# A change to a kernel

A Trainium2 kernel in Tile. Each change is traced through the code before it is run; then its result is given, and at the end why.

## The inputs

From the reference program:

~~~python
D_MODEL = 1024
BATCH = 1
SEQ = 256
DEPTH = 2
GRID_W = 64
CTX_LEN = 256
ROPE_THETA = 10000.0
NORM_EPS = 1e-6
SUBLN_EPS = 1e-5
LN_EPS = 1e-5
Q_BLOCK = 128
A_GROUPS = 8
A_WIDTH = D_MODEL // 2
A_GROUP_DIM = A_WIDTH // A_GROUPS
A_CHUNK = 128
B_HEADS = 4
B_HEAD_DIM = 64
B_V_DIM = 2 * B_HEAD_DIM
B_WIDTH = B_HEADS * B_V_DIM
B_QK = B_HEADS * 2 * B_HEAD_DIM
EVEN_IN = 3 * A_WIDTH + 2 * B_QK + 2 * B_WIDTH
EVEN_MIX = A_WIDTH + B_WIDTH
EVEN_SPLITS = (A_WIDTH, 2 * A_WIDTH, 3 * A_WIDTH, 3 * A_WIDTH + B_QK,
               3 * A_WIDTH + 2 * B_QK, 3 * A_WIDTH + 2 * B_QK + B_WIDTH)
C_HEADS = 8
C_NOPE = 128
C_ROPE = 64
C_V = 128
C_Q_RANK = 256
C_KV_RANK = 128
C_WIDTH = C_HEADS * C_V
ODD_IN = C_Q_RANK + C_KV_RANK + C_ROPE + C_WIDTH
ODD_SPLITS = (C_Q_RANK, C_Q_RANK + C_KV_RANK, C_Q_RANK + C_KV_RANK + C_ROPE)
N_EVEN = (DEPTH + 1) // 2
N_ODD = DEPTH // 2
F32 = jnp.float32
HEAD_DIM = 64
HEADS_A = 8
HEADS_B = 8
HEADS_C = 8
WIDTH = HEADS_A * HEAD_DIM
def setup_inputs(seed=0):
    out = dict(first_inputs(seed))
    for name, value in second_inputs(seed + 1).items():
        if name != "x":
            out[name + "_2"] = value
    return out
def setup_inputs(seed=0):
    import zlib
    import numpy as np
    out = dict(_drawn_inputs(seed))
    spreads = {}
    factors = {'norm_w': 8.0,
     'ada_b': 5.768,
     'a_bs': 8.0,
     'a_ln_w': 8.0,
     'a_ln_b': 8.0,
     'b_lq1': 8.0,
     'b_lk1': 4.053,
     'b_lq2': 189.136,
     'b_lk2': 8.0,
     'b_subln_w': 8.0,
     'c_q_norm_w': 8.0,
     'c_wq_b': 2.697,
     'c_kv_norm_w': 8.0,
     'final_w': 2.702,
     'norm_gain_2': 4.118,
     'forget_bias_2': 2.866}
    for name, (base, spread) in spreads.items():
        noise = np.random.default_rng([zlib.crc32(name.encode()), seed]).standard_normal(out[name].shape)
        drawn = base * np.exp(spread * noise) if base else spread * noise
        out[name] = __import__('jax').numpy.asarray(drawn.astype(out[name].dtype))
    for name, factor in factors.items():
        out[name] = (out[name] * factor).astype(out[name].dtype)
    return out
~~~

## The kernel

This version passes the check below. Parts that the changes do not touch are left out, as marked.

~~~python
import math
from collections import deque
from contextlib import ExitStack
import numpy as np
import concourse.bass as bass
import concourse.tile as tile
from concourse import mybir
from concourse._compat import with_exitstack
import concourse._compat as _compat
def _warn_once_fixed(msg, *args, **kwargs):
    kwargs.pop("level", None)
    pass
_compat.warn_once_per_call_stack = _warn_once_fixed
_compat.log.warn_once_per_call_stack = _warn_once_fixed
try:
    import concourse.bass as _b
    _b.log.warn_once_per_call_stack = _warn_once_fixed
except Exception:
    pass
FT = mybir.dt.float32
FR = mybir.dt.float32r
AF = mybir.ActivationFunctionType
OP = mybir.AluOpType
AX = mybir.AxisListType
D = 1024
S = 256
NT = S // 128
KD = D // 128
BIG = 1e30
LOW = -2e38
GONE = -3e38
TOPK = 64
def _units(w):
    k, n = w.shape
    return w.reshape(k // 256, 2, 128, n // 512, 512).transpose(3, 0, 2, 1, 4).reshape(n // 512, k // 256, 128, 1024)
def _unit1(w):
    k, n = w.shape
    return w.reshape(k // 256, 2, 128, n).transpose(0, 2, 1, 3).reshape(k // 256, 128, 2 * n)
def _fcol(v):
    return v.reshape(-1, 128).T
def _consts():
# ... lines 42 to 57 left out
    sin2 = np.concatenate([-np.sin(a2), np.sin(a2)], axis=1).astype(f32)
    def tok(t):
        return t.reshape(NT, 128, -1).transpose(1, 0, 2).reshape(128, -1)
    big = np.concatenate([np.eye(128, dtype=f32), cmask, ctri, up, tok(cosl), tok(sinl), tok(cos2), tok(sin2)], axis=1)
    sel = np.tile(np.eye(2, dtype=f32), (2, 1))
    return big, sel
def _layout(i):
# ... lines 65 to 74 left out
    o["ada1"] = np.concatenate([_units(i["ada_w"][0][:, 2 * D:]), _units(i["ada_w"][1])])
    o["ew_in"] = _units(i["even_w_in"][0])
    o["a_ws"] = i["a_ws"][0].transpose(2, 0, 1)
    o["rows"] = np.concatenate([i["a_ln_w"][0], i["a_ln_b"][0], i["b_subln_w"][0], i["b_lq1"][0], i["b_lk1"][0],
                                i["b_lq2"][0], i["b_lk2"][0], i["c_q_norm_w"][0], i["c_kv_norm_w"][0]])
    o["rows2"] = np.concatenate([i["final_w"], i["norm_gain_2"][0], i["norm_gain_2"][1], i["final_gain_2"]]).reshape(4, D)
    o["fb"] = i["forget_bias_2"]
    o["ew_out"] = _units(i["even_w_out"][0])
    ow = i["odd_w_in"][0]
    o["ow_in"] = _unit1(ow[:, :448])
    o["ow_z"] = _units(ow[:, 448:])
    wq = i["c_wq_b"][0].reshape(256, 8, 192)
    o["wq"] = _units(np.concatenate([wq[:, :, :128].reshape(256, 1024), wq[:, :, 128:].reshape(256, 512)], axis=1))
    wkv = i["c_wkv_b"][0].reshape(128, 8, 2, 128)
    o["wk"] = wkv[:, :, 0, :].transpose(2, 1, 0).reshape(128, 2, 512).transpose(1, 0, 2)
    o["wv"] = wkv[:, :, 1, :].reshape(128, 2, 512).transpose(1, 0, 2)
    o["ow_out"] = _units(i["odd_w_out"][0])
    w2 = i["w_in_2"]
    o["w2"] = np.stack([_units(np.concatenate([w2[l][:, :6656], w2[l][:, 6736:]], axis=1)) for l in range(2)])
    o["w2m"] = np.stack([_unit1(w2[l][:, 6656:6736]) for l in range(2)])
    o["wb"] = np.stack([np.stack([_units(i["w_branch_2"][l, n]) for n in range(3)]) for l in range(2)])
    o["wo2"] = np.stack([_units(i["w_out_2"][l]) for l in range(2)])
    o["const"], o["sel"] = _consts()
    return {k: np.ascontiguousarray(v) for k, v in o.items()}
@with_exitstack
def kernel_body(ctx: ExitStack, tc: tile.TileContext, A, out):
    nc = tc.nc
    v_, s_, g_, pe = nc.vector, nc.scalar, nc.gpsimd, nc.tensor
    def pool(name, bufs, space=None):
        kw = {"space": space} if space is not None else {}
        return ctx.enter_context(tc.tile_pool(name=name, bufs=bufs, **kw))
    cst = pool("cst", 1)
    wp = pool("wp", 4)
    e8 = pool("e8", 8)
    xp = pool("xp", 1)
    wk = pool("wk", 1)
    sm = pool("sm", 4)
    dr = pool("dr", 2, bass.MemoryType.DRAM)
    pm = pool("pm", 3, bass.MemoryType.PSUM)
    pS = pool("ps", 2, bass.MemoryType.PSUM)
    pT = pool("pt", 2, bass.MemoryType.PSUM)
    pO = pool("po", 1, bass.MemoryType.PSUM)
    NHL = 12
    nbuf = {"t1": 6, "t2": 7, "t4": 4, "t8": 8, "a4": 2}
    def T(tag, shape, name="t", dt=FT):
        return (e8 if tag == "t8" else wk).tile(shape, dt, tag=tag, bufs=nbuf[tag], name=name)
    def bc(ap, shape):
        return ap.to_broadcast(shape)
    def tt(eng, o, a, b, op):
        eng.tensor_tensor(o, a, b, op=op)
    def split(src, shape, hi, lo):
        s_.copy(hi, src)
        tt(v_, lo, src, hi.bitcast(FT), OP.subtract)
    def load_unit(ap, n=1024, lo_eng=None, parts=2):
        raw = wp.tile([128, 1024], FT, tag="raw", bufs=4)
        nc.sync.dma_start(raw[:, :n], ap)
        out = []
        m = n // parts
        for c in range(parts):
            hi = wp.tile([128, 512], FR, tag="hi", bufs=NHL, name="hi")
            lo = wp.tile([128, 512], FR, tag="lo", bufs=NHL, name="lo")
            src = raw[:, c * m:(c + 1) * m]
            s_.copy(hi[:, :m], src)
            tt(lo_eng or v_, lo[:, :m], src, hi[:, :m].bitcast(FT), OP.subtract)
            out.append((hi, lo))
        return out
    main, bg, bg2 = [], deque(), []
    rate = [1]
    AHEAD = 4
    def stage(loads, fn, r=None):
        main.append((loads, fn, r))
    def pump(n=None):
        if bg2:
            next(bg2[0], None)
        for _ in range(rate[0] if n is None else n):
            while bg:
                try:
                    next(bg[0])
                    break
                except StopIteration:
                    bg.popleft()
    deferred = []
    def later(fn):
        deferred.append(fn)
    def flush():
        while deferred:
            deferred.pop(0)()
    def drain():
        flush()
        while bg:
            pump(1)
    def run_main(pre=()):
        pre = list(pre)
        for i, (loads, fn, r) in enumerate(main):
            units = pre + [ld() for ld in loads[len(pre):]]
            pre = [ld() for ld in main[i + 1][0][:AHEAD]] if i + 1 < len(main) else []
            if r is not None:
                rate[0] = r
            fn(units)
    def loads(ap, n=1024):
        return [(lambda u=u: load_unit(ap[u], n)) for u in range(ap.shape[0])]
    def mm3(o, lh, ll, rh, rl, first, last):
        pe.matmul(o, lh, rh, start=first, stop=False)
        pe.matmul(o, lh, rl, start=False, stop=False)
        pe.matmul(o, ll, rh, start=False, stop=last)
    def pcopy(o, a, i):
        if i % 2:
            v_.tensor_copy(o, a)
        else:
            s_.copy(o, a)
    def proj_tok(units, n, xts, evac, c0=0, n1=None):
        n1 = n if n1 is None else n1
        for xh, xl, t0, t in xts:
            ps = pm.tile([128, 512], FT, tag="mm")
            o = ps[:, :n1 - c0]
            nk = 2 * len(units)
            for k in range(nk):
                hi, lo = units[k // 2][k % 2]
                mm3(o, xh[:, k, t0:t0 + 128], xl[:, k, t0:t0 + 128], hi[:, c0:n1], lo[:, c0:n1],
                    k == 0, k == nk - 1)
            flush()
            evac(t, o)
            pump()
    def proj_feat(units, xh, xl, evac, c=0):
        nk = 2 * len(units)
        for cb in range(4):
            ps = pm.tile([128, 512], FT, tag="mm")
            o = ps[:, :S]
            for k in range(nk):
                hi, lo = units[k // 2][k % 2]
                b = cb * 128
                mm3(o, hi[:, b:b + 128], lo[:, b:b + 128], xh[:, k, :], xl[:, k, :], k == 0, k == nk - 1)
            flush()
            evac(c * 4 + cb, o)
            pump()
    cs = cst.tile([128, 384 + 128 + 256 + 256 + 64], FT, name="cs")
    ident = cst.tile([128, 128], FT, name="ident")
    sel = cst.tile([4, 2], FT, name="sel")
    cols = cst.tile([128, 16 + 48 + 8], FT, name="cols")
    cc = cst.tile([128, 8, 2], FT, name="cc")
    nrm = cst.tile([128, 384], FT, name="nrm")
    lrow = T("t2", [128, 384], "lrow")
    ln = T("t4", [128, 1024], "ln")
    s_.dma_start(cc, A["cc"])
    s_.dma_start(ident, A["const"][:, 0:128])
    s_.dma_start(sel, A["sel"])
    s_.dma_start(cols, A["cols"])
    start_units = {}
    def ld0(j):
        start_units["a", j] = [load_unit(A["ada0"][j, u], lo_eng=(g_, v_)[u]) for u in range(2)]
    def ldw(u):
        start_units["w", u] = load_unit(A["ew_in"][1, u])
    h = {nm: T("t8", [128, NT, D], "h_" + nm) for nm in ("x", "ctx")}
    nc.sync.dma_start(h["x"][:, 0, :], A["x"][0])
    ld0(0)
    for nm, t in (("x", 1), ("ctx", 0), ("ctx", 1)):
        nc.sync.dma_start(h[nm][:, t, :], A[nm][t])
    cmask = cs[:, 0:384]
    ctri = cs[:, 384:512]
    up = cs[:, 512:768]
    ones = cst.tile([128, 128], FR, name="ones")
# ... lines 236 to 241 left out
    mhalf = cst.tile([128, 8], FT, name="mhalf")
    v_.memset(mhalf, -0.5)
    def rsqrt_mean(ssq, n, width, eps):
        ms = sm.tile([128, 8], FT, tag="ms")
        v_.tensor_scalar(ms[:, :n], ssq, 1.0 / width, eps, op0=OP.mult, op1=OP.add)
        r = sm.tile([128, 8], FT, tag="rs")
        tt(g_, r[:, :n], ms[:, :n], mhalf[:, :n], OP.pow)
        return r
    def junk():
        return wk.tile([128, 512], mybir.dt.bfloat16, tag="junk", bufs=1, name="junk")
    def sumsq(src, n):
        ssq = sm.tile([128, 1], FT, tag="ssq")
        s_.activation(junk()[:, :n], src, AF.Square, accum_out=ssq)
        return ssq
    ssqs = {}
    def half_ssq(key, c, src):
        if c == 0:
            ssqs[key] = sm.tile([128, 2], FT, tag="ssqh", bufs=6, name="ssqh")
        s_.activation(junk()[:, :512], src, AF.Square, accum_out=ssqs[key][:, c:c + 1])
    def rsqrt_halves(q, eps):
        ms = sm.tile([128, 1], FT, tag="msh", name="msh")
        v_.tensor_scalar(ms, q[:, 0:1], q[:, 1:2], 1.0 / D, op0=OP.add, op1=OP.mult)
        v_.tensor_scalar(ms, ms, eps, None, op0=OP.add)
        r = sm.tile([128, 1], FT, tag="rsh", name="rsh")
        tt(g_, r, ms, mhalf[:, 0:1], OP.pow)
        return r
    ccs = cst.tile([128, 8, 2], FT, name="ccs")
# ... lines 269 to 271 left out
    c4 = cst.tile([128, 8, 4], FR, name="c4")
    v_.tensor_copy(c4[:, :, 0:2], ccs)
    tt(v_, c4[:, :, 2:4], ccs, c4[:, :, 0:2].bitcast(FT), OP.subtract)
    mod = [cst.tile([128, 8, 2, 2], FT, name=f"mod{l}") for l in range(2)]
    gate = [None, None]
    def mod_write(l, k, p2):
        m = mod[l][:, k]
        for i in range(2):
            b = 16 + 24 * l + 8 * i + k
            v_.tensor_scalar(m[:, i, :], p2[:, i, :], cols[:, b:b + 1], None, op0=OP.add)
        v_.tensor_scalar(m[:, 1, :], m[:, 1, :], 1.0, cols[:, l * 8 + k:l * 8 + k + 1], op0=OP.add, op1=OP.mult)
    def ada_block(j):
        units = start_units.pop(("a", j))
        ps = pT.tile([128, 512], FT, tag="pt", name="ps_ada")
# ... lines 286 to 292 left out
        p2 = pO.tile([128, 2, 2], FT, tag="o")
# ... lines 294 to 296 left out
    gcol = [cst.tile([128, 8, 2 - l], FT, name=f"gcol{l}") for l in range(2)]
    DVE_C = ()
    def ada_sums():
        due = None
        for l, c in ((0, 4), (0, 5), (1, 0), (1, 2), (1, 1), (1, 3), (1, 4), (1, 5)):
            nq = 1 if (l == 1 and c > 3) else 2
            acc = T("a4", [128, 2, 512], "acc")
            for u in range(4):
                w = wp.tile([128, 1024], FT, tag="raw", bufs=4, name="adaw")
                nc.sync.dma_start(w, A["ada1"][c + (2 if l else -4), u])
                for k in range(2):
                    if c in DVE_C and u + k > 0:
                        for q in range(nq):
                            v_.scalar_tensor_tensor(acc[:, q, :], w[:, k * 512:(k + 1) * 512],
                                                    ccs[:, 2 * u + k, q:q + 1], acc[:, q, :], op0=OP.mult, op1=OP.add)
                        continue
                    p = acc if u + k == 0 else T("t4", [128, 2, 512], "adap")
                    for q in range(nq):
                        s_.mul(p[:, q, :], w[:, k * 512:(k + 1) * 512], ccs[:, 2 * u + k, q:q + 1])
                    if p is not acc:
                        tt(g_, acc[:, :nq, :], acc[:, :nq, :], p[:, :nq, :], OP.add)
                if u == 3 and due is not None:
                    ada_end(*due)
                    due = None
                yield
            due = (l, c, nq, acc)
        yield
        ada_end(*due)
    def ada_end(l, c, nq, acc):
        red = sm.tile([128, 4, 2], FT, tag="red", bufs=1)
        for q in range(nq):
            pt = pT.tile([128, 4, 128], FT, tag="pt")
# ... lines 329 to 332 left out
        for j in range(4):
            b = 16 + 24 * l + 8 * i + k0 + j
            dst = mod[l][:, k0 + j, i, :] if c < 4 else gcol[l][:, k0 + j, :]
            v_.tensor_scalar(dst, red[:, j, :nq], cols[:, b:b + 1], None, op0=OP.add)
            if i == 1:
                v_.tensor_scalar(dst, dst, 1.0, cols[:, l * 8 + k0 + j:l * 8 + k0 + j + 1], op0=OP.add, op1=OP.mult)
    def make_gate(l):
        gate[l] = T("t8", [128, 2 - l, D], f"gate{l}")
        for q in range(2 - l):
            for c in range(2):
                dg = T("t2", [128, 4, 128], "dg")
                tt(v_, dg, bc(ident[:, None, :], [128, 4, 128]),
                   bc(gcol[l][:, c * 4:(c + 1) * 4, q:q + 1], [128, 4, 128]), OP.mult)
                dh, dl = (T("t2", [128, 512], "dgs", FR) for _ in range(2))
                df = dg.rearrange("p a b -> p (a b)")
                s_.copy(dh, df)
                tt(v_, dl, df, dh.bitcast(FT), OP.subtract)
                p2 = pm.tile([128, 512], FT, tag="mm")
                pe.matmul(p2, ones, dh, start=True, stop=False)
                pe.matmul(p2, ones, dl, start=False, stop=True)
                pcopy(gate[l][:, q, c * 512:(c + 1) * 512], p2, c)
    def norm_rows(src):
        for c in range(2):
            half_ssq("in", c, src[:, c * 512:(c + 1) * 512])
        r = rsqrt_halves(ssqs.pop("in"), 1e-6)
        xs = T("t4", [128, D], "xs")
        v_.tensor_scalar(xs, src, r, None, op0=OP.mult)
        return xs
    def modulate(src, k, l, q, X, sl):
        n = sl.stop - sl.start
        a, b = mod[l][:, k, 1, q:q + 1], mod[l][:, k, 0, q:q + 1]
        f = T("t1", [128, 256], "f")
        v_.tensor_scalar(f[:, :n], src, a, b, op0=OP.mult, op1=OP.add)
        s_.copy(X[0][:, k, sl], f[:, :n])
        tt(v_, X[1][:, k, sl], f[:, :n], X[0][:, k, sl].bitcast(FT), OP.subtract)
    def x_pair(nm, main=True):
        if main:
            return [xp.tile([128, KD, S], FR, tag=f"x{i}", name=f"x{i}_{nm}") for i in range(2)]
        return [T("t8", [128, KD, S], f"x{i}_{nm}", FR) for i in range(2)]
    def transpose_rows(xs, c):
        ps = pT.tile([128, 4, 128], FT, tag="pt")
        for j in range(4):
            pe.transpose(ps[:, j, :], xs[:, c * 512 + j * 128:c * 512 + (j + 1) * 128], ident)
        return ps
    raw_t = {nm: T("t8", [128, KD, S], "raw_" + nm) for nm in ("x", "ctx")}
    ld0(1)
    ldw(0)
    for nm in ("x", "ctx"):
        for t in range(NT):
            xs = norm_rows(h[nm][:, t, :])
            for c in range(2):
                ps = transpose_rows(xs, c)
                pcopy(raw_t[nm][:, c * 4:(c + 1) * 4, t * 128:(t + 1) * 128], ps, c)
    XL, XC = x_pair("l"), x_pair("c", False)
    xt4 = [(XL[0], XL[1], 0, 0), (XL[0], XL[1], 128, 1), (XC[0], XC[1], 0, 2), (XC[0], XC[1], 128, 3)]
    vn = T("t8", [128, 4, 512], "vn")
    ug = T("t8", [128, 4, 512], "ug")
    def ev_v(t, ps):
        s1 = sm.tile([128, 1], FT, tag="s1")
        s_.activation(vn[:, t, :], ps, AF.Gelu, accum_out=s1)
        mu = sm.tile([128, 1], FT, tag="mu")
        v_.tensor_scalar(mu, s1, 1.0 / 512, None, op0=OP.mult)
        v_.tensor_scalar(vn[:, t, :], vn[:, t, :], mu, None, op0=OP.subtract)
        ssq = sumsq(vn[:, t, :], 512)
        r = rsqrt_mean(ssq, 1, 512, 1e-5)
        v_.scalar_tensor_tensor(vn[:, t, :], vn[:, t, :], r[:, 0:1], ln_w, op0=OP.mult, op1=OP.mult)
        tt(v_, vn[:, t, :], vn[:, t, :], ln_b, OP.add)
    ps4 = [pm.tile([128, 512], FT, tag="mm", name=f"ps{t}") for t in range(3)]
    ps4.append(pS.tile([128, 512], FT, tag="s", name="ps3"))
    for j in range(KD):
        if j + 2 < KD:
            ld0(j + 2)
        if j % 2 == 1 and j < KD - 1:
            ldw((j + 1) // 2)
        ada_block(j)
        for q, (nm, X) in enumerate((("x", XL), ("ctx", XC))):
            modulate(raw_t[nm][:, j, :], j, 0, q, X, slice(0, S))
        hi, lo = start_units["w", j // 2][j % 2]
        for xh, xl, t0, t in xt4:
            mm3(ps4[t], xh[:, j, t0:t0 + 128], xl[:, j, t0:t0 + 128], hi, lo, j == 0, j == KD - 1)
    nc.sync.dma_start(ln, A["rows"][0:1024].partition_broadcast(128))
    nc.sync.dma_start(lrow, A["rows"][1024:1408].partition_broadcast(128))
    nc.sync.dma_start(nrm, A["rows"][1408:1792].partition_broadcast(128))
    nc.sync.dma_start(cs, A["const"][:, 128:])
    v_.tensor_copy(ones, cs[:, 640:768])
    def first(units):
        for t in range(4):
            ev_v(t, ps4[t])
    stage([], first)
    def ev_u(t, ps):
        s_.activation(ug[:, t, :], ps, AF.Gelu)
    def tok(n, xts, evac, **kw):
        return lambda units: proj_tok(units, n, xts, evac, **kw)
    stage(loads(A["ew_in"][0]), tok(512, xt4, ev_u))
    lam = cst.tile([128, 4], FT, name="lam")
    sub4 = cst.tile([128, 128], FT, name="sub4")
    lam_init = 0.8 - 0.6 * math.exp(-0.3 * 0)
    def make_lam(units):
        lj = T("t1", [128, 2, 64], "lj")
        for m in range(2):
            b = 128 + 128 * m
            tt(v_, lj[:, m, :], lrow[:, b:b + 64], lrow[:, b + 64:b + 128], OP.mult)
        v_.tensor_reduce(lam[:, 0:2], lj, axis=AX.X, op=OP.add)
        s_.activation(lam[:, 0:2], lam[:, 0:2], AF.Exp)
        tt(v_, lam[:, 2:3], lam[:, 0:1], lam[:, 1:2], OP.subtract)
        v_.tensor_scalar(lam[:, 2:3], lam[:, 2:3], lam_init, None, op0=OP.add)
        v_.tensor_scalar(sub4, subln, 0.5 * (1.0 - lam_init), None, op0=OP.mult)
        bg2.append(ada_sums())
    stage([], make_lam)
    def rope64(dst, src, t, nh):
        n = nh * 64
        tmp = T("t2", [128, 512], "ropet")
        tt(v_, dst.rearrange("p (h d) -> p h d", d=64), src.rearrange("p (h d) -> p h d", d=64),
           bc(cosl[:, t, None, :], [128, nh, 64]), OP.mult)
        s5 = src.rearrange("p (h g a j) -> p h g a j", g=2, a=2, j=16)
        t5 = tmp[:, :n].rearrange("p (h g a j) -> p h g a j", g=2, a=2, j=16)
        sn = sinl[:, t, :].rearrange("p (g a j) -> p g a j", g=2, a=2)
        for a in range(2):
            tt(v_, t5[:, :, :, a, :], s5[:, :, :, 1 - a, :], bc(sn[:, None, :, a, :], [128, nh, 2, 16]), OP.mult)
        tt(v_, dst, dst, tmp[:, :n], OP.add)
    L0 = {}
    def ev_qk(nm, sc):
        def f(t, ps):
            if t == 0:
                L0[nm] = T("t8", [128, 4, 512], nm) if sc else [T("t8", [128, 4, 512], nm, FR) for _ in range(2)]
            dst = L0[nm]
            q = T("t2", [128, 512], "qtok")
            if t < NT:
                rope64(q, ps, t, 8)
            else:
                s_.copy(q, ps)
            def post():
                p4 = transpose_rows(q, 0)
                sl = slice(t * 128, (t + 1) * 128)
                if sc is None:
                    s_.copy(dst[0][:, :, sl], p4)
                    tt(v_, dst[1][:, :, sl], p4, dst[0][:, :, sl].bitcast(FT), OP.subtract)
                else:
                    s_.mul(dst[:, :, sl], p4, sc)
            later(post)
        return f
    def ev_bv(t, ps):
        if t == 0:
            L0["V"] = T("t8", [128, 4, 512], "V")
        pcopy(L0["V"][:, t, :], ps, t)
    def after(fn, *pieces):
        def f(units):
            fn(units)
            for g, c in pieces:
                g(c)
        return f
    stage(loads(A["ew_in"][4]), tok(512, xt4, ev_qk("KT", None)))
    stage(loads(A["ew_in"][5]), tok(512, xt4, ev_bv))
    def mixing():
        ws = T("t4", [128, 8, 128], "ws")
        nc.sync.dma_start(ws, A["a_ws"])
        for g2 in range(4):
            ps = pO.tile([128, 2, 4, 64], FT, tag="o")
            for j in range(2):
                g = g2 * 2 + j
                pe.matmul(ps[:, j], ws[:, g, :], vn[:, :, g * 64:(g + 1) * 64], start=True, stop=True)
                u = ug[:, :, g * 64:(g + 1) * 64]
                v_.scalar_tensor_tensor(u, ps[:, j], cols[:, 64 + g:65 + g], u, op0=OP.add, op1=OP.mult)
            yield
    stage([], lambda units: bg.appendleft(mixing()))
    stage(loads(A["ew_in"][3]), tok(512, xt4, ev_qk("QT", -(64 ** -0.5))))
    def ev_bz(t, ps):
        if t == 0:
            L0["cat_b"] = T("t8", [128, 4, 512], "cat_b")
        z = L0["cat_b"][:, t, :]
        s_.activation(z, ps, AF.Tanh, scale=0.5)
        v_.scalar_tensor_tensor(z, z, 1.0, ps, op0=OP.add, op1=OP.mult)
    def diff_head(t, hd, o_ps, qs):
        KT, V = L0["KT"], L0["V"]
        lat = t < NT
        nk = 512 if lat else 256
        e = T("t4", [128, 2, 512], "e")
        rs = sm.tile([128, 2], FT, tag="rsum")
        for m in range(2):
            r = slice(64 * m, 64 * m + 64)
            s = pS.tile([128, 512], FT, tag="s")
            ks = slice(0, 512) if lat else slice(256, 512)
            mm3(s[:, :nk], qs[0][r, hd, :], qs[1][r, hd, :], KT[0][r, hd, ks], KT[1][r, hd, ks], True, True)
            mn = sm.tile([128, 1], FT, tag="mn")
            v_.tensor_reduce(mn, s[:, :nk], axis=AX.X, op=OP.min)
            s_.activation(e[:, m, :nk], s[:, :nk], AF.Exp, bias=mn, scale=-1.0, accum_out=rs[:, m:m + 1])
        yield
        rr = sm.tile([128, 2], FT, tag="rr")
        v_.reciprocal(rr, rs)
        v_.tensor_scalar(e[:, 0, :nk], e[:, 0, :nk], rr[:, 0:1], None, op0=OP.mult)
        v_.tensor_scalar(e[:, 1, :nk], e[:, 1, :nk], rr[:, 1:2], lam[:, 2:3], op0=OP.mult, op1=OP.mult)
        a = T("t2", [128, 512], "a")
        tt(v_, a[:, :nk], e[:, 0, :nk], e[:, 1, :nk], OP.subtract)
        n = nk // 128
        pt = pT.tile([128, 4, 128], FT, tag="pt")
        for j in range(n):
            pe.transpose(pt[:, j, :], a[:, j * 128:(j + 1) * 128], ident)
        at = T("t2", [128, 4, 128], "at")
        pcopy(at[:, :n], pt[:, :n], hd)
        yield
        for j in range(n):
            kt = j if lat else 2 + j
            pe.matmul(o_ps[:, hd, :], at[:, j, :], V[:, kt, hd * 128:(hd + 1) * 128], start=j == 0, stop=j == n - 1)
    def skew(gens):
        live = []
        gens = iter(gens)
        while True:
            g = next(gens, None)
            if g is not None:
                live.append(g)
            if not live:
                return
            for g in list(live):
                try:
                    next(g)
                except StopIteration:
                    live.remove(g)
            yield
    def diff_all():
        o_ps, qs = {}, {}
        def one(t, hd):
            if hd == 0:
                qs[t] = [T("t2", [128, 4, 128], "qs", FR) for _ in range(2)]
                qt = L0["QT"][:, :, t * 128:(t + 1) * 128]
                s_.copy(qs[t][0], qt)
                tt(v_, qs[t][1], qt, qs[t][0].bitcast(FT), OP.subtract)
                o_ps[t] = pO.tile([128, 4, 128], FT, tag="o", name="o_ps")
            yield from diff_head(t, hd, o_ps[t], qs[t])
            if hd < 3:
                return
            o = o_ps[t]
            ssq = sm.tile([128, 4], FT, tag="ssq4")
            for i in range(4):
                s_.activation(junk()[:, :128], o[:, i, :], AF.Square, accum_out=ssq[:, i:i + 1])
            r = rsqrt_mean(ssq, 4, 128, 1e-5)
            ob = T("t2", [128, 4, 128], "ob")
            for i in range(4):
                v_.scalar_tensor_tensor(ob[:, i, :], o[:, i, :], r[:, i:i + 1], sub4, op0=OP.mult, op1=OP.mult)
            z = L0["cat_b"][:, t, :]
            tt(v_, z, z, ob.rearrange("p h d -> p (h d)"), OP.mult)
        yield from skew(one(t, hd) for t in range(4) for hd in range(4))
    def ev_az(t, ps):
        z = T("t2", [128, 512], "qtok")
        s_.activation(z, ps, AF.Tanh, scale=0.5)
        v_.scalar_tensor_tensor(z, z, 1.0, ps, op0=OP.add, op1=OP.mult)
        v_.scalar_tensor_tensor(ug[:, t, :], z, 0.5, ug[:, t, :], op0=OP.mult, op1=OP.mult)
    stage(loads(A["ew_in"][6]), tok(512, xt4, ev_bz), 2)
    def go_attn(units):
        drain()
        bg.append(diff_all())
    main.insert(len(main) - 1, ([], go_attn, 2))
    stage(loads(A["ew_in"][2]), tok(512, xt4, ev_az), 2)
    def mk_gate(units):
        drain()
        make_gate(0)
    stage([], mk_gate)
    ct4 = []
    def concat(units):
        drain()
        for nm in ("x", "ctx"):
            h[nm] = T("t8", [128, NT, D], "h2_" + nm)
            nc.sync.dma_start(h[nm], A[nm].rearrange("t p d -> p t d"))
        CL, CX = x_pair("catl"), x_pair("catc", False)
        for c, src in ((0, ug), (1, L0["cat_b"])):
            for t in range(4):
                X = CL if t < NT else CX
                p4 = transpose_rows(src[:, t, :], 0)
                sl = slice((t % NT) * 128, (t % NT) * 128 + 128)
                hi, lo = X[0][:, c * 4:c * 4 + 4, sl], X[1][:, c * 4:c * 4 + 4, sl]
                s_.copy(hi, p4)
                tt(v_, lo, p4, hi.bitcast(FT), OP.subtract)
        ct4.extend([(CL[0], CL[1], 0, 0), (CL[0], CL[1], 128, 1), (CX[0], CX[1], 0, 2), (CX[0], CX[1], 128, 3)])
    stage([], concat)
    def gated_res(l, c, then=None):
        def f(t, ps):
            nm, q = ("x", 0) if t < NT else ("ctx", 1)
            d = h[nm][:, t % NT, c * 512:(c + 1) * 512]
            tmp = T("t2", [128, 512], "res")
            tt(v_, tmp, ps, gate[l][:, q, c * 512:(c + 1) * 512], OP.mult)
            tt(v_, d, d, tmp, OP.add)
            if l == 0 or t < NT:
                half_ssq((nm, t % NT), c, d)
            if l == 1:
                if c == 0 and t == 0:
                    B2["fin"] = row_gain(0)
                    B2["h"] = T("t8", [128, NT, D], "hx")
                hw = B2["h"][:, t, c * 512:(c + 1) * 512]
                tt(v_, hw, d, B2["fin"][:, c * 512:(c + 1) * 512], OP.mult)
                half_ssq(("w", t), c, hw)
            if then is not None:
                then(t)
        return f
    X1, B2 = {}, {}
    def row_gain(i):
        gt = T("t4", [128, D], "gain")
        g_.dma_start(gt, A["rows2"][i].partition_broadcast(128))
        return gt
    def norm1(t):
        nm, q = ("x", 0) if t < NT else ("ctx", 1)
        if t % NT == 0:
            X1[nm] = x_pair("1" + nm, q == 0)
        X = X1[nm]
        r = rsqrt_halves(ssqs.pop((nm, t % NT)), 1e-6)
        xs = T("t4", [128, D], "xs")
        sl = slice((t % NT) * 128, (t % NT + 1) * 128)
        for c in range(2):
            cl = slice(c * 512, (c + 1) * 512)
            v_.tensor_scalar(xs[:, cl], h[nm][:, t % NT, cl], r, None, op0=OP.mult)
        def post():
            for c in range(2):
                ps = transpose_rows(xs, c)
                f = T("t2", [128, 4, 128], "f4")
                for j in range(4):
                    k = c * 4 + j
                    s_.activation(f[:, j, :], ps[:, j, :], AF.Identity, bias=mod[1][:, k, 0, q:q + 1],
                                  scale=mod[1][:, k, 1, q:q + 1])
                hi, lo = X[0][:, c * 4:c * 4 + 4, sl], X[1][:, c * 4:c * 4 + 4, sl]
                v_.tensor_copy(hi, f)
                tt(v_, lo, f, hi.bitcast(FT), OP.subtract)
        later(post)
    stage(loads(A["ew_out"][0]), tok(512, ct4, gated_res(0, 0)))
    stage(loads(A["ew_out"][1]), tok(512, ct4, gated_res(0, 1, norm1)))
    O1 = {}
    def ev_in(t, ps):
        if t == 0:
            ckq = T("t8", [128, 4, 512], "ckq", FR)
            O1["cq"] = [ckq[:, i, :].rearrange("p (k t) -> p k t", k=2) for i in range(2)]
            O1["ck"] = [ckq[:, 2 + i, :].rearrange("p (k t) -> p k t", k=4) for i in range(2)]
            ckv = T("t8", [128, 4, 512], "ckv", FR)
            O1["kr"] = [ckv[:, i, :].rearrange("p (k t) -> p k t", k=4) for i in range(2)]
            O1["cv"] = [ckv[:, 2 + i, :].rearrange("p (k t) -> p k t", k=4) for i in range(2)]
        cqT, ckT, krT, cv = O1["cq"], O1["ck"], O1["kr"], O1["cv"]
        o = 256 if t < NT else 0
        kt = t + 2 if t < NT else t - 2
        n = T("t2", [128, 448], "cqn")
        ssq = sm.tile([128, 2], FT, tag="ssq2")
        s_.activation(junk()[:, :128], ps[:, o:o + 128], AF.Square, accum_out=ssq[:, 1:2])
        if t < NT:
            s_.activation(junk()[:, :256], ps[:, 0:256], AF.Square, accum_out=ssq[:, 0:1])
            r = rsqrt_mean(ssq[:, 0:1], 1, 256, 1e-6)
            v_.scalar_tensor_tensor(n[:, 0:256], ps[:, 0:256], r[:, 0:1], qnw, op0=OP.mult, op1=OP.mult)
        r = rsqrt_mean(ssq[:, 1:2], 1, 128, 1e-6)
        v_.scalar_tensor_tensor(n[:, 256:384], ps[:, o:o + 128], r[:, 0:1], kvnw, op0=OP.mult, op1=OP.mult)
        s_.copy(cv[0][:, kt, :], n[:, 256:384])
        tt(v_, cv[1][:, kt, :], n[:, 256:384], cv[0][:, kt, :].bitcast(FT), OP.subtract)
        kr = T("t1", [128, 128], "kr")
        if t < NT:
            rope64(kr[:, 0:64], ps[:, 384:448], t, 1)
        else:
            v_.tensor_copy(kr[:, 0:64], ps[:, 128:192])
        v_.tensor_copy(kr[:, 64:128], kr[:, 0:64])
        def post():
            pt = pT.tile([128, 4, 128], FT, tag="pt")
            if t < NT:
                for i in range(2):
                    pe.transpose(pt[:, i, :], n[:, i * 128:(i + 1) * 128], ident)
            pe.transpose(pt[:, 2, :], n[:, 256:384], ident)
            pe.transpose(pt[:, 3, :], kr, ident)
            if t < NT:
                sl = slice(t * 128, (t + 1) * 128)
                s_.copy(cqT[0][:, :, sl], pt[:, 0:2, :])
                tt(v_, cqT[1][:, :, sl], pt[:, 0:2, :], cqT[0][:, :, sl].bitcast(FT), OP.subtract)
            s_.copy(ckT[0][:, kt, :], pt[:, 2, :])
            tt(v_, ckT[1][:, kt, :], pt[:, 2, :], ckT[0][:, kt, :].bitcast(FT), OP.subtract)
            s_.copy(krT[0][:, kt, :], pt[:, 3, :])
            tt(v_, krT[1][:, kt, :], pt[:, 3, :], krT[0][:, kt, :].bitcast(FT), OP.subtract)
        later(post)
    def odd_in(units):
        XL, XC = X1["x"], X1["ctx"]
        proj_tok(units, 448, [(XL[0], XL[1], 0, 0), (XL[0], XL[1], 128, 1)], ev_in)
        proj_tok(units, 448, [(XC[0], XC[1], 0, 2), (XC[0], XC[1], 128, 3)], ev_in, c0=256)
    def ev_silu_t(dst):
        def f(cb, ps):
            s_.activation(dst[:, cb, :], ps, AF.Tanh, scale=0.5)
            v_.scalar_tensor_tensor(dst[:, cb, :], dst[:, cb, :], 1.0, ps, op0=OP.add, op1=OP.mult)
        return f
    def odd_z(c):
        def f(units):
            if c == 0:
                O1["z"] = T("t8", [128, 8, S], "zT")
            proj_feat(units, X1["x"][0], X1["x"][1], ev_silu_t(O1["z"]), c)
        return f
    def ev_qr(t, ps):
# ... lines 716 to 723 left out
        def post():
            qs = q2.rearrange("p h a d -> p (h a d)").bitcast(FT)
            for c in range(2):
                pcopy(O1["qr"][:, c * 4:c * 4 + 4, t * 128:(t + 1) * 128], transpose_rows(qs, c), c)
        later(post)
    def odd_qr(units):
        c = O1["cq"]
        proj_tok(units, 512, [(c[0], c[1], 0, 0), (c[0], c[1], 128, 1)], ev_qr)
    def hl(tag, src, name):
        t = T(tag, [128, 2, S], name, FR)
        s_.copy(t[:, 0, :], src)
        tt(v_, t[:, 1, :], src, t[:, 0, :].bitcast(FT), OP.subtract)
        return t
    def odd_qn(c):
        def f(units):
            if c == 0:
                O1["qp"] = [T("t8", [128, 8, S], f"qp{i}", FR) for i in range(2)]
            wk_hi, wk_lo = units[1][0]
            def ev(cb, ps):
                qn = hl("t2", ps, "qn")
                def post():
                    b = slice(cb % 4 * 128, cb % 4 * 128 + 128)
                    p = pm.tile([128, 512], FT, tag="mm", name="qp")
                    mm3(p[:, :S], wk_hi[:, b], wk_lo[:, b], qn[:, 0, :], qn[:, 1, :], True, True)
                    qh, ql = (x[:, cb, :] for x in O1["qp"])
                    s_.mul(qh, p[:, :S], -sc1)
                    v_.scalar_tensor_tensor(ql, p[:, :S], -sc1, qh.bitcast(FT), op0=OP.mult, op1=OP.subtract)
                later(post)
            proj_feat(units[:1], O1["cq"][0], O1["cq"][1], ev, c)
            if c == 1:
                flush()
        return f
    sc1 = (128 + 64) ** -0.5
    def mla_head(hd):
# ... lines 758 to 761 left out
        for t in range(NT):
            sl = slice(t * 128, (t + 1) * 128)
            s = (pS if t == 0 else pm).tile([128, 512], FT, tag="s" if t == 0 else "mm", name="s")
# ... lines 765 to 767 left out
            mx = sm.tile([128, 1], FT, tag="mn")
            v_.tensor_reduce(mx, s, axis=AX.X, op=OP.min)
            e = T("t2", [128, 512], "a")
            rs = sm.tile([128, 2], FT, tag="rsum")
            s_.activation(e, s, AF.Exp, bias=mx, scale=-1.0, accum_out=rs[:, 0:1])
            rr = sm.tile([128, 2], FT, tag="rr")
            v_.reciprocal(rr[:, 0:1], rs[:, 0:1])
            s_.mul(e, e, rr[:, 0:1])
            es.append(e)
        yield
        ph, pl = (T("t4", [128, 4, S], "pt_sb", FR) for _ in range(2))
# ... lines 779 to 784 left out
        o = pO.tile([128, S], FT, tag="o")
# ... lines 786 to 791 left out
        OT = O1["o"]
        wh, wl = O1["wv"][hd // 4][0]
        b = slice(hd % 4 * 128, (hd % 4 + 1) * 128)
        ov = pm.tile([128, 512], FT, tag="mm", name="ov")[:, :S]
# ... lines 796 to 800 left out
    def mla_go(units):
        O1["wv"] = units
        bg.append(skew(mla_head(hd) for hd in range(8)))
    stage(loads(A["ow_in"], 896), odd_in, 0)
    stage(loads(A["ow_z"][0]), odd_z(0), 0)
    stage(loads(A["wq"][2]), odd_qr)
    for c in range(2):
        stage([lambda c=c: load_unit(A["wq"][c, 0]), lambda c=c: load_unit(A["wk"][c], 512, parts=1)], odd_qn(c))
    stage([lambda c=c: load_unit(A["wv"][c], 512, parts=1) for c in range(2)], mla_go)
    stage(loads(A["ow_z"][1]), after(odd_z(1), (make_gate, 1)), 1)
    stage([], lambda units: drain())
    def norm2(l, t, r=None):
        if t == 0:
            B2["X"] = x_pair("b2")
        X = B2["X"]
        if r is None:
            r = rsqrt_halves(ssqs.pop(("h", t)), 1e-6)
        xs = T("t4", [128, D], "xs")
# ... lines 819 to 822 left out
        def post():
            for c in range(2):
                ps = transpose_rows(xs, c)
                hi, lo = X[0][:, c * 4:c * 4 + 4, sl], X[1][:, c * 4:c * 4 + 4, sl]
                s_.copy(hi, ps)
                tt(v_, lo, ps, hi.bitcast(FT), OP.subtract)
        later(post)
    def between(t):
# ... lines 831 to 834 left out
        m = sm.tile([128, 2], FT, tag="mb", name="mb")
# ... lines 836 to 838 left out
        r2 = sm.tile([128, 2], FT, tag="r2b", name="r2b")
# ... lines 840 to 843 left out
    def odd_out(c, then=None):
        def f(units):
            OT = O1["o"]
            proj_tok(units, 512, [(OT[0], OT[1], 0, 0), (OT[0], OT[1], 128, 1)], gated_res(1, c, then))
        return f
    stage(loads(A["ow_out"][0]), odd_out(0))
    stage(loads(A["ow_out"][1]), odd_out(1, between))
    def rope16(dst, src, t, nh):
        s3 = src.rearrange("p (h d) -> p h d", d=64)
        d3 = dst.rearrange("p (h d) -> p h d", d=64)
        ab = T("t1", [128, 2, 8, 16], "rab")
        a, b = ab[:, 0], ab[:, 1]
        tt(v_, a[:, :nh], s3[:, :, 0:16], bc(cos2[:, t, None, :], [128, nh, 16]), OP.mult)
        for i in range(2):
            tt(v_, b[:, :nh, 8 * i:8 * i + 8], s3[:, :, 8 - 8 * i:16 - 8 * i],
               bc(sin2[:, t, None, 8 * i:8 * i + 8], [128, nh, 8]), OP.mult)
        tt(v_, d3[:, :, 0:16], a[:, :nh], b[:, :nh], OP.add)
    kbd = []
    RATE = (3, 1, 1)
    def layer2(l):
        Y = {}
        def xts():
            X = B2["X"]
            return [(X[0], X[1], 0, 0), (X[0], X[1], 128, 1)]
        def w2(c, fn, r=None):
            stage(loads(A["w2"][l, c]), fn, r)
        def toks(n, evac):
            return lambda units: proj_tok(units, n, xts(), evac)
        def feats(evac, c=0):
            return lambda units: proj_feat(units, B2["X"][0], B2["X"][1], evac, c)
        def ev_rope(get):
            def f(t, ps):
                dst = get(t)[:, t, :]
                s_.copy(dst, ps)
                rope16(dst, ps, t, 8)
            return f
        def q_split(src, sc):
            q = T("t2", [128, 2, S], "qs", FR)
            s_.mul(q[:, 0, :], src, sc)
            v_.scalar_tensor_tensor(q[:, 1, :], src, sc, q[:, 0, :].bitcast(FT), op0=OP.mult, op1=OP.subtract)
            return q
        def k_split(src, i):
            kb = kbd[i]
            for hh in range(2):
                r = slice(64 * hh, 64 * hh + 64)
                k2 = src[r].rearrange("p (k c) -> p k c", k=2)
                s_.copy(kb[r, 0, :, hh, :], k2)
                tt(v_, kb[r, 1, :, hh, :], k2, kb[r, 0, :, hh, :].bitcast(FT), OP.subtract)
            return kb
        def pair_scores(q, kb):
            s0 = pS.tile([128, 512], FT, tag="s", name="s0")
            k0, k1 = (kb[:, i].rearrange("p k h c -> p (k h c)") for i in range(2))
            mm3(s0[:, 0:256], q[:, 0, 0:128], q[:, 1, 0:128], k0[:, 0:256], k1[:, 0:256], True, True)
            s1 = pS.tile([128, 512], FT, tag="s", name="s1")
            mm3(s1, q[:, 0, 128:256], q[:, 1, 128:256], k0, k1, True, True)
            s1 = s1.rearrange("p (k h c) -> p k h c", k=2, h=2)
            return lambda hh: (s0[:, hh * 128:hh * 128 + 128], s1[:, :, hh, :])
        def hviews(x):
            return x[:, 0:128], x[:, 128:384].rearrange("p (k c) -> p k c", k=2)
        def get_qi(t):
            if t == 0:
                Y["qi"] = T("t4", [128, NT, 512], "qi")
            return Y["qi"]
        w2(12, toks(512, ev_rope(get_qi)), 0)
        def ev_misc(t, ps):
            if t == 0:
                dsa = T("a4", [128, 1024], "dsa")
                Y["isc"], Y["dbias"], Y["kiT"] = dsa[:, 0:384], dsa[:, 384:768], dsa[:, 768:1024]
                Y["wi"] = sm.tile([128, NT, 8], FT, tag="wi", bufs=1, name="wi")
                Y["fl"] = sm.tile([128, NT, 8], FT, tag="fl", bufs=1, name="fl")
                Y["fb"] = sm.tile([128, 8], FT, tag="fb", bufs=1, name="fb")
# ... lines 915 to 921 left out
            pt = pT.tile([128, 4, 128], FT, tag="pt")
            pe.transpose(pt[:, 0, :], k, ident)
            v_.tensor_copy(Y["kiT"][:, t * 128:(t + 1) * 128], pt[:, 0, :])
        def misc(units):
            xh, xl = B2["X"]
            ps = pm.tile([128, 512], FT, tag="mm")
# ... lines 928 to 933 left out
            pt = pT.tile([128, 4, 128], FT, tag="pt")
            for t in range(NT):
                pe.transpose(pt[:, t, 0:80], m[:, t * 128:(t + 1) * 128], ident[0:80, 0:80])
            for t in range(NT):
                ev_misc(t, pt[:, t, 0:80])
            bg.append(select())
            bg.append(fox_sum())
        stage(loads(A["w2m"][l], 160), misc, 0)
        def fox_sum():
            fl = Y["fl"]
            def t16(tag):
                return sm.tile([128, NT, 8], FT, tag=tag, bufs=1, name=tag)
# ... lines 946 to 961 left out
            cps = pO.tile([8, S], FT, tag="o")
# ... lines 963 to 966 left out
            Y["cd"] = dr.tile([8, S], FT, tag="cd", name="cd")
            g_.dma_start(Y["cd"], cT)
            yield
        def fox_bias(hd):
            b = T("t1", [128, 384], "fbias")
            cd = Y["cd"]
            g_.dma_start(b[:, 0:128], cd[hd, 0:128].partition_broadcast(128))
            g_.dma_start(b[:, 128:384], cd[hd].partition_broadcast(128))
            for c in (0, 256):
                tt(g_, b[:, c:c + 128], b[:, c:c + 128], cmask[:, 0:128], OP.add)
            return b
        def select():
# ... lines 979 to 981 left out
            def one(pr):
                pt = pT.tile([128, 4, 128], FT, tag="pt")
# ... lines 984 to 988 left out
                for hh in range(2):
# ... lines 990 to 993 left out
                    for t, sl in halves:
                        w = wi[:, t, hd:hd + 1]
                        if hd == 0:
                            v_.tensor_scalar(isc[:, sl], rl[:, sl], w, None, op0=OP.mult)
                        else:
                            v_.scalar_tensor_tensor(isc[:, sl], rl[:, sl], w, isc[:, sl], op0=OP.mult, op1=OP.add)
            yield from skew(one(pr) for pr in range(4))
            for b in (0, 256):
                tt(v_, isc[:, b:b + 128], isc[:, b:b + 128], ctri, OP.add)
            for _ in range(TOPK // 8):
                for t, sl in halves:
                    m8 = sm.tile([128, 8], FT, tag="m8")
# ... lines 1006 to 1011 left out
        def attention(n):
            QK, V, gT, O = Y["QK", n], Y["V", n], Y["gT", n], Y["O", n]
            def one(pr):
                bias = [cmask if n == 0 else Y["dbias"] if n == 1 else fox_bias(pr * 2 + hh) for hh in range(2)]
                if n < 2:
                    pt = pT.tile([128, 4, 128], FT, tag="pt")
                    for i in range(4):
                        pe.transpose(pt[:, i, :], QK[:, i // 2, i % 2, pr * 128:(pr + 1) * 128], ident)
                    qk = pt.rearrange("p (i t) c -> p i (t c)", i=2)
                else:
                    qk = QK[:, :, pr, :]
                q, kb = q_split(qk[:, 0, :], -(64 ** -0.5)), k_split(qk[:, 1, :], pr % 2)
# ... lines 1024 to 1026 left out
                for hh in range(2):
                    e = T("t2", [128, 512], "a")[:, 0:384]
                    mn = sm.tile([128, 2], FT, tag="mn2")
                    rs = sm.tile([128, 2], FT, tag="rsum")
# ... lines 1031 to 1035 left out
                    rr = sm.tile([128, 2], FT, tag="rr")
                    v_.reciprocal(rr, rs)
                    for t, sl in enumerate((slice(0, 128), slice(128, 384))):
                        v_.tensor_scalar(e[:, sl], e[:, sl], rr[:, t:t + 1], None, op0=OP.mult)
                    es.append(e)
                yield
                ps = []
                for hh in range(2):
                    pt = pT.tile([128, 4, 128], FT, tag="pt")
# ... lines 1045 to 1047 left out
                    pcopy(p.rearrange("p (j q) -> p j q", j=3), pt[:, 0:3, :], hh)
                    ps.append(p)
                yield
                o = pO.tile([128, S], FT, tag="o", name="o")
# ... lines 1052 to 1061 left out
        for n in range(3):
            def get(i, n=n):
                def f(t):
                    if t == 0 and i == 0:
                        Y["QK", n] = T("t8", [128, 2, NT, 512], "QK")
                    return Y["QK", n][:, i]
                return f
            def ev_c(i, n=n):
                def f(cb, ps):
                    if cb == 0 and i == 0:
                        Y["QK", n] = T("t8", [128, 2, 4, S], "QK")
                    pcopy(Y["QK", n][:, i, cb, :], ps, cb + i)
                return f
            def ev_v2(t, ps, n=n):
                if t == 0:
                    VG = T("t8", [128, 8, S], "VG")
                    Y["V", n] = VG[:, 0:4, :].rearrange("p a b -> p (a b)").rearrange("p (t n) -> p t n", t=NT)
                    Y["gT", n] = VG[:, 4:8, :]
                pcopy(Y["V", n][:, t, :], ps, t)
            def ev_g2(cb, ps, n=n):
                ev_silu_t(Y["gT", n])(cb, ps)
            def start_attn(units, n=n):
                O2 = T("t8", [128, 8, S], "O2", FR)
                Y["O", n] = [O2[:, 0:4, :], O2[:, 4:8, :]]
                bg.append(attention(n))
            for i in range(2):
                w2(4 * n + i, toks(512, ev_rope(get(i))) if n < 2 else feats(ev_c(i)), RATE[n])
            w2(4 * n + 2, toks(512, ev_v2))
            w2(4 * n + 3, feats(ev_g2))
            stage([], start_attn)
        for n in range(3):
            for c in range(2):
                def merge(units, n=n, c=c):
                    if c == 0:
                        Y["tm", n] = T("t8", [128, 8, S], "tm")
                    tm = Y["tm", n]
                    proj_feat(units, B2["X"][0], B2["X"][1],
                              lambda cb, ps: s_.activation(tm[:, cb, :], ps, AF.Tanh, scale=0.5), c)
                w2(13 + 2 * n + c, merge, 1)
            def ev_y(cb, ps, n=n):
# ... lines 1102 to 1113 left out
                if n == 2:
                    M = Y["M"]
                    s_.copy(M[0][:, cb, :], mg[:, cb, :])
                    tt(v_, M[1][:, cb, :], mg[:, cb, :], M[0][:, cb, :].bitcast(FT), OP.subtract)
            for c in range(2):
                def branch(units, n=n, c=c):
                    if n == 2:
                        drain()
                    O = Y["O", n]
                    proj_feat(units, O[0], O[1], lambda cb, ps: ev_y(cb, ps, n), c)
                stage(loads(A["wb"][l, n, c]), branch)
        def res(c):
            def f(t, ps):
                d = B2["h"][:, t, c * 512:(c + 1) * 512]
                if c == 0 and t == 0:
                    B2["gain" if l == 0 else "fin"] = row_gain(2 if l == 0 else 3)
                v_.scalar_tensor_tensor(d, ps, 0.25, d, op0=OP.mult, op1=OP.add)
                half_ssq(("h", t), c, d)
                if c == 1 and l == 0:
                    norm2(1, t)
                if c == 1 and l == 1:
                    last(t)
            return f
        for c in range(2):
            def fin(units, c=c):
                M = Y["M"]
                proj_tok(units, 512, [(M[0], M[1], 0, 0), (M[0], M[1], 128, 1)], res(c))
            stage(loads(A["wo2"][l, c]), fin)
    def last(t):
        r = rsqrt_halves(ssqs.pop(("h", t)), 1e-6)
        y = T("t4", [128, D], "y")
        for c in range(2):
            cl = slice(c * 512, (c + 1) * 512)
            v_.scalar_tensor_tensor(y[:, cl], B2["h"][:, t, cl], r, B2["fin"][:, cl], op0=OP.mult, op1=OP.mult)
            nc.sync.dma_start(out[t * 128:(t + 1) * 128, cl], y[:, cl])
    def mk_kbd(units):
        for i in range(2):
            kb = T("a4", [128, 2, 2, 2, 128], "kbd", FR) if i == 0 else cst.tile([128, 2, 2, 2, 128], FR, name="kbd1")
            z = T("t2", [128, 512], "zero")
            g_.memset(z, 0.0)
            for c in range(2):
                v_.tensor_copy(kb[:, c].rearrange("p k h c -> p (k h c)"), z)
            kbd.append(kb)
    main.insert(len(main) - 2, ([], mk_kbd, None))
    layer2(0)
    layer2(1)
    run_main()
def kernel(**inputs):
# ... lines 1162 to 1167 left out
    for name, a in _layout(inputs).items():
        arrays[f"in_{name}_dram"] = a
        aps[name] = nc.dram_tensor(f"in_{name}_dram", a.shape, _mybir.dt.from_np(a.dtype), kind="ExternalInput").ap()
    out = nc.dram_tensor("out_0_dram", (S, D), _mybir.dt.from_np(np.dtype("float32")), kind="ExternalOutput").ap()
# ... lines 1172 to 1176 left out
~~~

## The check

Each version is built for the chip and then run in the instruction-level simulator with its race detector on. The run must end, and the outputs must be finite and agree with the reference within bounds. A version can fail by a data race, a semaphore race, a deadlock, NaN or inf, wrong values, a read of memory that it has not written, or a refusal by the build. The simulator fills memory that was never written with NaN and refuses most reads of bytes that still belong to an earlier tile. Tile gives a tile its slot at its first write; tiles of one tag take their slots in the order in which the code first writes them, while other ready work may be reordered; a deadlock over slots is found when the kernel is built.

## Change 1, to the kernel above

~~~diff
--- before.py
+++ after.py
@@ -139,13 +139,14 @@
             out.append((hi, lo))
         return out
     main, bg, bg2 = [], deque(), []
-    rate = [1]
+    rate = [1, 1]
     AHEAD = 4
     def stage(loads, fn, r=None):
         main.append((loads, fn, r))
     def pump(n=None):
-        if bg2:
-            next(bg2[0], None)
+        for _ in range(rate[1] if n is None else 0):
+            if bg2:
+                next(bg2[0], None)
         for _ in range(rate[0] if n is None else n):
             while bg:
                 try:
@@ -169,7 +170,7 @@
             units = pre + [ld() for ld in loads[len(pre):]]
             pre = [ld() for ld in main[i + 1][0][:AHEAD]] if i + 1 < len(main) else []
             if r is not None:
-                rate[0] = r
+                rate[:2] = r if isinstance(r, tuple) else (r, 1)
             fn(units)
     def loads(ap, n=1024):
         return [(lambda u=u: load_unit(ap[u], n)) for u in range(ap.shape[0])]
@@ -418,6 +419,7 @@
     def first(units):
         for t in range(4):
             ev_v(t, ps4[t])
+        bg2.append(ada_sums())
     stage([], first)
     def ev_u(t, ps):
         s_.activation(ug[:, t, :], ps, AF.Gelu)
@@ -437,7 +439,6 @@
         tt(v_, lam[:, 2:3], lam[:, 0:1], lam[:, 1:2], OP.subtract)
         v_.tensor_scalar(lam[:, 2:3], lam[:, 2:3], lam_init, None, op0=OP.add)
         v_.tensor_scalar(sub4, subln, 0.5 * (1.0 - lam_init), None, op0=OP.mult)
-        bg2.append(ada_sums())
     stage([], make_lam)
     def rope64(dst, src, t, nh):
         n = nh * 64
@@ -451,6 +452,7 @@
             tt(v_, t5[:, :, :, a, :], s5[:, :, :, 1 - a, :], bc(sn[:, None, :, a, :], [128, nh, 2, 16]), OP.mult)
         tt(v_, dst, dst, tmp[:, :n], OP.add)
     L0 = {}
+    R2 = (0, 0, 2, 1)
     def ev_qk(nm, sc):
         def f(t, ps):
             if t == 0:
@@ -576,12 +578,12 @@
         s_.activation(z, ps, AF.Tanh, scale=0.5)
         v_.scalar_tensor_tensor(z, z, 1.0, ps, op0=OP.add, op1=OP.mult)
         v_.scalar_tensor_tensor(ug[:, t, :], z, 0.5, ug[:, t, :], op0=OP.mult, op1=OP.mult)
-    stage(loads(A["ew_in"][6]), tok(512, xt4, ev_bz), 2)
+    stage(loads(A["ew_in"][6]), tok(512, xt4, ev_bz), (2, R2[0]))
     def go_attn(units):
         drain()
         bg.append(diff_all())
-    main.insert(len(main) - 1, ([], go_attn, 2))
-    stage(loads(A["ew_in"][2]), tok(512, xt4, ev_az), 2)
+    main.insert(len(main) - 1, ([], go_attn, (2, R2[0])))
+    stage(loads(A["ew_in"][2]), tok(512, xt4, ev_az), (2, R2[1]))
     def mk_gate(units):
         drain()
         make_gate(0)
@@ -650,8 +652,8 @@
                 v_.tensor_copy(hi, f)
                 tt(v_, lo, f, hi.bitcast(FT), OP.subtract)
         later(post)
-    stage(loads(A["ew_out"][0]), tok(512, ct4, gated_res(0, 0)))
-    stage(loads(A["ew_out"][1]), tok(512, ct4, gated_res(0, 1, norm1)))
+    stage(loads(A["ew_out"][0]), tok(512, ct4, gated_res(0, 0)), (1, R2[2]))
+    stage(loads(A["ew_out"][1]), tok(512, ct4, gated_res(0, 1, norm1)), (1, R2[3]))
     O1 = {}
     def ev_in(t, ps):
         if t == 0:
~~~

### Trace

1. The hunks in order.
 - `rate = [1, 1]`: the second number is the count of `bg2` steps per pump. `pump` takes `rate[1]` steps when `n is None` and none when `n` is given.
 - `run_main`: `rate[:2] = r if isinstance(r, tuple) else (r, 1)`.
 - `first` now does `bg2.append(ada_sums())`, and `make_lam` no longer does. This moves the first uses of tags `a4`, `raw` and `t4` (`acc`, `adaw`, `adap`) and of `pt` and `red` in `ada_end`.
 - `R2 = (0, 0, 2, 1)` sets rates: `ew_in[6]` and `go_attn` get (2, 0), `ew_in[2]` (2, 0), `ew_out[0]` (1, 2), `ew_out[1]` (1, 1).
 - No shape, dtype, bank or operand changes. Only the program position of the `ada_sums` steps moves.

2. Steps of `ada_sums`. Each of the eight (l, c) items yields four times, so item i (from 0) covers calls 4i+1 to 4i+4. `due = (l, c, nq, acc)` is set after item i's fourth yield, and `if u == 3 and due is not None: ada_end(*due)` runs in the next item's last call.
 - `ada_end` of item i therefore runs in call 4i+8.
 - (0,4): call 8. (0,5): call 12. (1,0): 16. (1,2): 20. (1,1): 24. (1,3): 28. (1,4): 32.
 - (1,5) comes after the extra `yield`: call 33 yields and call 34 runs `ada_end`.

3. Is the unpacking of rates sound? An integer r gives (r, 1), a tuple is copied as it is, and a stage with r None keeps the last pair. `mk_gate` and `concat` therefore keep (2, 0). `range(rate[0] if n is None else n)` still indexes an integer. This is plain Python and builds.

4. Does the earlier start upset tags? `first` queues the generator but does not step it; call 1 is the first pump of the `ew_in[0]` stage. By then `ln`, the one startup `t4` tile still needed, has had its reads coded by `ev_v` in `first`. `ccs`, which `s_.mul` reads, feeds `c4` far earlier. `cols` is loaded at the top. `lrow` is tag `t2`, and neither `ev_u` nor the printed lines of `ada_sums` and `ada_end` take a `t2` tile before `make_lam` reads it. `acc` is `a4` with two slots; item i+2 takes item i's slot at call 4i+9, after `ada_end` of item i at 4i+8. Closed by those positions.

5. Calls before `make_gate(0)`. `proj_tok` over `xt4` pumps four times per stage.
 - The stages are `ew_in[0]`, `[4]`, `[5]`, `[3]`, all at rate[1] = 1: calls 1 to 16.
 - `main.insert(len(main) - 1, ...)` puts `go_attn` before `ew_in[6]`. Its `drain` calls `pump(1)`, which now takes no `bg2` step.
 - `ew_in[6]` and `ew_in[2]` take 0, and `mk_gate`'s drain takes 0.
 - Total 16. `make_gate(0)` reads `gcol[0]`, written at calls 8 and 12. That read is covered.

6. Calls before `norm1`. `concat` drains with 0 steps. `ew_out[0]` at (1, 2) takes 4 × 2 = 8, making 24. Call 24 finishes item 5's sums and runs `ada_end` of item 4, (1,1). Item 5, (1,3), is summed but not yet ended.

7. The trips of `ew_out[1]`, rate (1, 1). `proj_tok` does the matmuls, then `flush()`, `evac(t, o)`, `pump()`.
 - t = 0: nothing is deferred; `norm1(0)` defers `post`; the pump makes call 25 (item 6, u = 0, no `ada_end`).
 - t = 1: `flush()` runs `post(0)` with 25 calls done. It loops over c and j, so k = 0..7, and reads `bias=mod[1][:, k, 0, q:q + 1]` and `scale=mod[1][:, k, 1, q:q + 1]`. The pump is call 26.
 - t = 2: `post(1)` after 26. t = 3: `post(2)` after 27, then the pump makes call 28, which runs `ada_end(1, 3, ...)`.
 - So `post(0)`, `post(1)` and `post(2)` all come before item 5's write in program order.

8. Could another line have written that quarter of `mod[1]`? `dst = mod[l][:, k0 + j, i, :] if c < 4` covers one (i, k0) quarter per c; the lines that set i and k0 are left out, but four items of four columns are needed to cover 8 × 2. `mod[1]` comes from `cst.tile` with no printed memset. `mod_write` takes l, and its call inside `ada_block` is partly left out; yet `_layout` puts all of `ada_w[1]` into `ada1`, which only `ada_sums` loads, and `ada_block` uses the `ada0` units. The printed lines give that quarter no other writer.

9. Would Tile's dependency tracking hold the activation until the later write? Its edges come from earlier accesses in the traced order. With the read traced first, the write at call 28 only becomes a write after a read, so the read is not held. The tile has its slot already, since (1,0) wrote to it at call 16, so this is no slot deadlock.

10. Cross-check against the version before. There, calls began at `ew_in[4]`: 12, one from the `go_attn` drain (mixing's last step), 8 from `ew_in[6]` and `ew_in[2]`, three from `mk_gate`'s drain (19 steps of `diff_all`, 16 already pumped), and 4 in `ew_out[0]`: 28 before `ew_out[1]`. The change arrives there with 24, and the four missing calls are the ones that write the last quarter.

11. `make_gate(1)`: 28 after `ew_out[1]`, `odd_in` with r = 0 takes 4 to reach 32, and `odd_z(0)` takes 4 more, past 34. This one is in time.

12. Weighing. The only fault found is fixed by program order and so holds on every schedule: three `post` calls read four columns of `mod[1]` as the scale or bias of an `activation` before anything writes them. The bytes are in a `cst` tile never written there, so the simulator's fill is NaN. The read of unwritten memory comes first. The forecast is failure by a read of memory never written.

Verdict before the run: it reads memory that it has not written, or goes out of bounds (chance of passing: 4 in 100).

### Result

The version read memory that it had not written, or went out of bounds.

~~~text
RuntimeError: Attempt to read data for sbuf tensor mod1_136 (id: 31) accessed memory that's uninitialized
~~~

## Trying a fix

Step 7 found this: the message's uninitialized `mod1_136` is `mod[1]`, read by `post(0)` in `ew_out[1]` after 25 calls, while call 28 writes the last quarter. Setting `R2[1]` to 1 supplies the four missing calls in `ew_in[2]`, where the earlier kernel also took one per pump.

~~~diff
--- before.py
+++ after.py
@@ -453,5 +453,5 @@
         tt(v_, dst, dst, tmp[:, :n], OP.add)
     L0 = {}
-    R2 = (0, 0, 2, 1)
+    R2 = (0, 1, 2, 1)
     def ev_qk(nm, sc):
         def f(t, ps):
~~~

Calls now run 16, then 20 after `ew_in[2]`, then 28 after `ew_out[0]`, so `ada_end(1, 3, ...)` precedes every `norm1` post. `ew_out[1]` reaches 32 and `odd_in` passes 34, before `make_gate(1)`. The risk is slots of `t4` and `pt` shared with `diff_all` in `ew_in[2]`, but the earlier kernel interleaved them there too. Later stages were never simulated with this order, which leaves a small doubt. Chance of passing: 90 in 100.

The patched version passed the check.

The run confirms that 28 calls before `ew_out[1]` suffice and the check found no second fault in the patched version; the patched version was not run on a chip. The patch cures the order rather than hiding the read. It gives up one part of the change, the pause of `ada_sums` in `ew_in[2]`, and keeps the pause in `ew_in[6]`, the earlier start and the double rate in `ew_out[0]`. No other consumer needs mending in the printed lines.

## Why change 1 failed

The deciding rule comes from the code: Python order fixes which access Tile sees first, and a later write cannot feed an earlier read. Before the change, the steps taken in `ew_in[6]`, in `ew_in[2]` and in the two drains put the last write ahead of every `post` in `norm1`. The fault is real on a chip too: the `activation` would scale or shift by whatever those bytes held (not run).

The trace in hindsight. No step decided it alone: steps 2, 5, 6 and 7 hold, and their counts agree with the message and with the patched version's pass. Step 10's 12 + 1 + 8 + 3 + 4 = 28 also holds for the earlier version. Step 8 rested partly on left-out lines of `ada_block` and `ada_end`, inferring from `_layout` that no other writer exists; the message supports that inference. Step 4's tag check also touches left-out `ada_end` lines; the patched version's pass raises no objection there.

To carry over. When a change retimes a background generator whose steps are driven by pumps, count the steps that finish before each consumer's code runs, deferred callbacks included, and compare that count with the step that writes the last piece the consumer reads.
